# A change to a kernel

A Trainium2 kernel in Tile. Each change is traced through the code before it is run; then its result is given, and at the end why.

## The inputs

From the reference program:

~~~python
D_MODEL = 1024
BATCH = 1
SEQ = 512
DEPTH = 2
CTX_LEN = 256
GRID_W = 64
HEAD_DIM = 64
N_HEADS = D_MODEL // HEAD_DIM
A_GROUPS = N_HEADS // 4
B_HEADS = (N_HEADS - A_GROUPS) // 2
C_HEADS = N_HEADS - A_GROUPS - B_HEADS
A_WIDTH = A_GROUPS * HEAD_DIM
B_WIDTH = B_HEADS * HEAD_DIM
C_WIDTH = C_HEADS * HEAD_DIM
MIX_WIDTH = A_WIDTH + B_WIDTH + C_WIDTH
A_CHUNK = 128
WIN_ROWS = 8
WIN_COLS = 16
C_CHUNK = 64
C_CONV = 3
D_FF = ((8 * D_MODEL + 3 * 256 - 1) // (3 * 256)) * 256
N_MOD = 6
ROPE_BASE = 10000.0
EPS = 1e-6
SPLITS = (A_WIDTH, A_WIDTH,
          B_WIDTH, B_WIDTH, B_WIDTH,
          C_WIDTH, C_WIDTH, C_WIDTH, C_WIDTH,
          4 * C_HEADS)
IN_COLS = sum(SPLITS)
kernel_name = 'hybrid_gmlp_natten_mlstm_dit_block'
_drawn_inputs = setup_inputs
def setup_inputs(seed: int = 0) -> dict:
    key = jax.random.key(seed)
    ks = jax.random.split(key, 24)
    f32 = jnp.float32
    nrm = lambda k, shape, s: jax.random.normal(k, shape, f32) * s
    gate_i = nrm(ks[14], (DEPTH, 2, C_HEADS), 0.1)
    gate_f = jnp.linspace(3.0, 6.0, C_HEADS, dtype=f32) + nrm(ks[15], (DEPTH, 2, C_HEADS), 0.1)
    c_gate_b = jnp.stack([gate_i[:, 0], gate_f[:, 0], gate_i[:, 1], gate_f[:, 1]], axis=1)
    return {
        'x': nrm(ks[0], (BATCH, SEQ, D_MODEL), 1.0),
        'c': nrm(ks[1], (BATCH, D_MODEL), 1.0),
        'ctx': nrm(ks[2], (BATCH, CTX_LEN, D_MODEL), 1.0),
        'c_ctx': nrm(ks[3], (D_MODEL,), 1.0),
        'w_mod': nrm(ks[4], (DEPTH, D_MODEL, N_MOD * D_MODEL), 0.5 * D_MODEL ** -0.5),
        'b_mod': nrm(ks[5], (DEPTH, N_MOD * D_MODEL), 0.02),
        'norm1_g': 1.0 + nrm(ks[6], (DEPTH, D_MODEL), 0.02),
        'w_in': nrm(ks[7], (DEPTH, D_MODEL, IN_COLS), D_MODEL ** -0.5),
        'a_ln_g': 1.0 + nrm(ks[8], (DEPTH, A_GROUPS, HEAD_DIM), 0.02),
        'a_ln_b': nrm(ks[9], (DEPTH, A_GROUPS, HEAD_DIM), 0.02),
        'a_ws': nrm(ks[10], (DEPTH, A_GROUPS, A_CHUNK, A_CHUNK), A_CHUNK ** -0.5),
        'a_bs': 1.0 + nrm(ks[11], (DEPTH, A_GROUPS, A_CHUNK), 0.02),
        'b_rpb': nrm(ks[12], (DEPTH, B_HEADS, 2 * WIN_ROWS - 1, 2 * WIN_COLS - 1), 0.02),
        'c_conv_w': nrm(ks[13], (DEPTH, C_CONV, 2 * C_WIDTH), C_CONV ** -0.5),
        'c_conv_b': nrm(ks[16], (DEPTH, 2 * C_WIDTH), 0.02),
        'c_gate_b': c_gate_b,
        'w_out': nrm(ks[17], (DEPTH, MIX_WIDTH, D_MODEL), MIX_WIDTH ** -0.5),
        'norm2_g': 1.0 + nrm(ks[18], (DEPTH, D_MODEL), 0.02),
        'w_gate': nrm(ks[19], (DEPTH, D_MODEL, D_FF), D_MODEL ** -0.5),
        'w_up': nrm(ks[20], (DEPTH, D_MODEL, D_FF), D_MODEL ** -0.5),
        'w_down': nrm(ks[21], (DEPTH, D_FF, D_MODEL), D_FF ** -0.5),
        'final_g': 1.0 + nrm(ks[22], (D_MODEL,), 0.02),
    }
def setup_inputs(seed=0):
    import zlib
    import numpy as np
    out = dict(_drawn_inputs(seed))
    spreads = {}
    factors = {'a_ln_g': 24.559,
     'a_ln_b': 22.07,
     'a_bs': 23.591,
     'b_rpb': 200.0,
     'norm2_g': 4.895,
     'final_g': 23.353,
     'ctx': 2.739,
     'c_conv_b': 3.986}
    for name, (base, spread) in spreads.items():
        noise = np.random.default_rng([zlib.crc32(name.encode()), seed]).standard_normal(out[name].shape)
        drawn = base * np.exp(spread * noise) if base else spread * noise
        out[name] = __import__('jax').numpy.asarray(drawn.astype(out[name].dtype))
    for name, factor in factors.items():
        out[name] = (out[name] * factor).astype(out[name].dtype)
    return out
~~~

## The kernel

This version passes the check below. Parts that the changes do not touch are left out, as marked.

~~~python
from contextlib import ExitStack
import numpy as np
import concourse.bass as bass
import concourse.tile as tile
from concourse import mybir
from concourse._compat import with_exitstack
F32 = mybir.dt.float32
F32R = mybir.dt.float32r
AF = mybir.ActivationFunctionType
ALU = mybir.AluOpType
AX = mybir.AxisListType
PSUM = bass.MemoryType.PSUM
DRAM = bass.MemoryType.DRAM
D = 1024
KD = 8
NL = 512
NC = 256
EPS = 1e-6
ZU = 780
NSMALL = 48 + 8 + 8 + 18 + 6 + 24 + 8
C_ID, C_ONE, C_SUM, C_COS, C_SIN, C_SEL, NCONST = 0, 128, 129, 131, 643, 1155, 1219
FF_PIECES = [(0, 8), (8, 8), (16, 6)]
FF0_PIECES = [(f, 2) for f in range(0, 22, 2)]
HN = 384
KORD = [0, 2, 4, 6, 1, 3, 5, 7]
XA = (3, 7)
TRAIL = [(7, 1), (7, 1), (4, 2), (4, 2)]
HOLD = 2
FILL_MIX, FILL_FF = 2, 1
ORDERS = (
# ... lines 31 to 38 left out
FWD, BWD = [0, 1, 2, 3, 4, 5], [1, 0, 5, 4, 3, 2]
@with_exitstack
def tile_backbone(ctx: ExitStack, tc: tile.TileContext, A, out):
    nc = tc.nc
    te, ve, ac, gp, sp = nc.tensor, nc.vector, nc.scalar, nc.gpsimd, nc.sync
    const = ctx.enter_context(tc.tile_pool(name="const", bufs=1))
    par = ctx.enter_context(tc.tile_pool(name="par", bufs=1))
    hyp = ctx.enter_context(tc.tile_pool(name="hy", bufs=1))
    wraw = ctx.enter_context(tc.tile_pool(name="wraw", bufs=4))
    whl = ctx.enter_context(tc.tile_pool(name="whl", bufs=3))
    zc = ctx.enter_context(tc.tile_pool(name="zc", bufs=18))
    za = ctx.enter_context(tc.tile_pool(name="za", bufs=7))
    wk = ctx.enter_context(tc.tile_pool(name="wk", bufs=9))
    tok = ctx.enter_context(tc.tile_pool(name="tok", bufs=1))
    st = ctx.enter_context(tc.tile_pool(name="st", bufs=3))
    mm = ctx.enter_context(tc.tile_pool(name="mm", bufs=3, space=PSUM))
    mx = ctx.enter_context(tc.tile_pool(name="mx", bufs=4, space=PSUM))
    md = ctx.enter_context(tc.tile_pool(name="md", bufs=1, space=PSUM))
    drp = ctx.enter_context(tc.tile_pool(name="drp", bufs=1, space=DRAM))
    cst = const.tile([128, C_SEL], F32, name="cst")
# ... lines 59 to 64 left out
    sel = const.tile([128, 64], F32R, name="sel")
    selp = const.tile([128, 2, 6, 64], F32R, name="selp")
    eps_c = const.tile([128, 1], F32, name="eps_c")
    ve.memset(eps_c, EPS)
    def late_consts():
        link(sp.dma_start(out=cst[:, C_COS:C_SEL], in_=A["consts"][:, C_COS:C_SEL]))
        raw = wkt("selraw")[:, 0:64]
        link(sp.dma_start(out=raw, in_=A["consts"][:, C_SEL:NCONST]))
        ve.tensor_copy(out=sel, in_=raw)
        ve.tensor_copy(
            out=selp,
            in_=raw.rearrange("p (d s) -> p d s", d=2)[:, :, 0:6]
            .unsqueeze(3).to_broadcast([128, 2, 6, 64]),
        )
    scr = const.tile([128, 1], F32, name="scr")
    def preload(func, prev=()):
        i = ac.activation(out=scr, in_=eps_c, func=func)
        tc.keep_in_program_order(i)
        for j in prev:
            after(i, j)
    def pst(pool, name="ps"):
        return pool.tile([128, 512], F32, tag="ps", name=name)
    def wkt(name="wk"):
        return wk.tile([128, 512], F32, tag="wk", name=name)
    def small(n, name="sm"):
        return st.tile([128, n], F32, tag="sm%d" % n, name=name)
    def zct(name, dt=F32):
        return zc.tile([128, ZU], dt, tag="z", name=name)
    def zat(name, dt=F32):
        return za.tile([128, 768], dt, tag="z", name=name)
    def split(hi, lo, src):
        ac.activation(out=hi, in_=src, func=AF.Copy)
        ve.tensor_tensor(out=lo, in0=src, in1=hi.bitcast(F32), op=ALU.subtract)
# ... lines 98 to 101 left out
    def link(i):
        if chain[0] is not None:
            after(i, chain[0])
            chain[0] = i
    def wload(src):
        n = src.shape[-1]
        raw = wraw.tile([128, 1024], F32, tag="w", name="wraw")
        link(sp.dma_start(out=raw[:, 0:n], in_=src))
        hi = whl.tile([128, 1024], F32R, tag="whi", name="whi")
        lo = whl.tile([128, 1024], F32R, tag="wlo", name="wlo")
        ac.activation(out=hi[:, 0:n], in_=raw[:, 0:n], func=AF.Copy)
        ve.tensor_tensor(out=lo[:, 0:n], in0=raw[:, 0:n], in1=hi[:, 0:n].bitcast(F32), op=ALU.subtract)
        return hi, lo
    def after(m, prev):
        tc.add_manual_dep(
            m.ins, prev.ins.name,
            mybir.DependencyInfo(mybir.DependencyClass.NoSync, mybir.DependencyReason.DATA), reason="psum group order")
    def dense(w, nk, parts, pool, ncol=128, share=None):
        hi, lo = w
        pss = []
        for i, (_, _, T) in enumerate(parts):
# ... lines 123 to 145 left out
        for _ in range(min(len(fill), fill_rate[0])):
# ... lines 147 to 151 left out
    def mod_tile(l):
        return par.tile([128, 48, 2], F32, tag="modT%d" % l, name="modT")
# ... lines 154 to 156 left out
        first = None
# ... lines 158 to 181 left out
    c_all = const.tile([128, 2, D], F32, name="c_all")
    def mod_steps(l, vs, single=False):
        modT, sm = mods[l], smalls[l]
        nts = {v: 1 if l == 1 and v >= 2 else 2 for v in vs}
        if single:
            items = [(v, i, (t,)) for v in vs for i in range(KD) for t in range(nts[v])]
        else:
            items = [(v, i, range(nts[v])) for v in vs for i in range(KD)]
        def step(v, i, ts):
            raw = wraw.tile([128, D], F32, tag="w", name="wmod")
            (gp if single else sp).dma_start(out=raw, in_=A["w_mod"][l, v, i])
            nt = nts[v]
            for t in ts:
                ve.scalar_tensor_tensor(
                    out=wraw.tile([128, D], F32, tag="w", name="junk") if t < ts[-1] else raw, in0=raw, scalar=1.0, in1=c_all[:, t, :], op0=ALU.mult, op1=ALU.mult,
                    accum_out=modT[:, v * 8 + i, t:t + 1])
            if i == KD - 1 and ts[-1] == nt - 1:
                rows = modT[:, v * 8:v * 8 + 8, 0:nt]
                ve.tensor_tensor(
                    out=rows, in0=rows, in1=sm["bmod"][:, v * 8:v * 8 + 8].unsqueeze(2).to_broadcast([128, 8, nt]), op=ALU.add)
                if v in (1, 4):
                    dst, ng = (a1s[l], sm["n1"]) if v == 1 else (a2s[l], sm["n2"])
                    ve.scalar_tensor_tensor(
                        out=dst[:, :, 0:nt], in0=rows, scalar=1.0, in1=ng.unsqueeze(2).to_broadcast([128, 8, nt]),
                        op0=ALU.add, op1=ALU.mult)
        return [lambda a=a: step(*a) for a in items]
    def load_small(l):
        t = par.tile([128, NSMALL], F32, tag="small%d" % l, name="small")
        link(sp.dma_start(out=t, in_=A["small"][l]))
        o, v = 0, {}
        for n, w in (("bmod", 48), ("n1", 8), ("n2", 8), ("cw", 18), ("cb", 6), ("gb", 24), ("fg", 8)):
            v[n] = t[:, o:o + w]
            o += w
        return v
    class Sumsq:
        def __init__(self, T, eng):
            self.T, self.eng, self.n = T, eng, 0
            self.acc = self.tmp("cs", "sqacc")
        def tmp(self, tag, name):
            if self.T > 390:
                return wkt(name)
            return wk.tile([128, 390], F32, tag=tag, name=name, bufs=2)
        def add(self, xk):
            T, acc = self.T, self.acc
            if self.n == 0:
                ac.activation(out=acc[:, 0:T], in_=xk, func=AF.Square)
            else:
                sq = self.tmp("bias", "sq")
                ac.activation(out=sq[:, 0:T], in_=xk, func=AF.Square)
                (ve if self.n == KD - 1 else self.eng).tensor_tensor(
                    out=acc[:, 0:T], in0=acc[:, 0:T], in1=sq[:, 0:T], op=ALU.add)
            self.n += 1
        def finish(self, tag, bcast=True):
            ps = pst(mx, "msps")
            for i in range(self.T // 128):
                te.matmul(out=ps[:, i:i + 1], lhsT=self.acc[:, i * 128:(i + 1) * 128], rhs=one_col)
            return rms_bc(ps, self.T, tag, bcast)
    def rms_bc(ps, T, tag, bcast=True):
# ... lines 240 to 242 left out
        ve.reciprocal(out=r[:, 0:nt], in_=r[:, 0:nt])
# ... lines 244 to 250 left out
        bc = wkt("rb")[:, 0:T] if T > 390 else wk.tile([128, 390], F32, tag="cs", name="rb", bufs=2)[:, 0:T]
        ac.activation(out=bc, in_=bp[:, 0:T], func=AF.Copy)
        return bc
    def modulate(k, xk, bc, T, hi, lo, a_t, modT, shrow, s, second):
        if second:
            t = wk.tile([128, 390], F32, tag="bias", name="hn", bufs=2)[:, 0:T]
        else:
            t = wkt("hn")[:, 0:T]
        sh = modT[:, shrow * 8 + k, s:s + 1]
        sc = a_t[:, k, s:s + 1]
        ve.scalar_tensor_tensor(out=t, in0=xk, scalar=sc, in1=bc, op0=ALU.mult, op1=ALU.mult)
        ia = ac.activation(out=hi, in_=t, func=AF.Identity, bias=sh)
        iv = ve.scalar_tensor_tensor(out=lo, in0=t, scalar=sh, in1=hi.bitcast(F32), op0=ALU.add, op1=ALU.subtract)
        return ia, iv
    def hy_tiles(lat, ctxp):
        t = {}
        if lat:
            t["lh"] = hyp.tile([128, KD, NL], F32R, tag="lh", name="lh")
            t["ll"] = hyp.tile([128, KD, NL], F32R, tag="ll", name="ll")
        if ctxp:
            t["ch"] = hyp.tile([128, KD, NC], F32R, tag="ch", name="ch")
            t["cl"] = hyp.tile([128, KD, NC], F32R, tag="cl", name="cl")
        return t
    def x_tiles():
        return [(zat if k < 7 else zct)("x%d" % k) for k in range(KD)]
    c_act = zat("c_act")[:, 0:KD * 32].rearrange("p (k s) -> p k s", k=KD)
    gp.memset(c_act, 0.0)
    xd = drp.tile([KD, 128, 768], F32, name="xd")
    x = [zct("x%d" % k) for k in range(KD)]
    c_in = const.tile([128, KD, 2], F32, name="c_in")
    sp.dma_start(out=c_in, in_=A["cond"])
    silu_c = ac.activation(out=c_act[:, :, 0:2], in_=c_in, func=AF.Silu)
    after(ac.activation(out=scr, in_=eps_c, func=AF.Sqrt), silu_c)
    ss = small(6, "ss")
    for toks in ((2, 3, 4, 5), (0, 1)):
        raws = []
        for i in toks:
            if i in (5, 0, 1):
                raw = whl.tile([128, 1024], F32, tag="whi", name="xraw")
            else:
                raw = wraw.tile([128, 1024], F32, tag="w", name="xraw")
# ... lines 292 to 294 left out
            xsq = whl.tile([128, 1024], F32, tag="wlo", name="xsq")
# ... lines 296 to 310 left out
    a1s = [par.tile([128, KD, 2], F32, tag="a1_%d" % l, name="a1") for l in range(2)]
    a2s = [par.tile([128, KD, 2], F32, tag="a2_%d" % l, name="a2") for l in range(2)]
    def norm1_begin(l, h, x, stream, ssq=None):
        s, o, T, m = (("l", 256, NL, 0), ("c", 0, NC, 1))[stream]
        h["b" + s] = rms_bc(ss[:, o // 128:], T, s) if l == 0 else ssq.finish(s)
        h[s + "h"] = hyp.tile([128, KD, T], F32R, tag=s + "h", name=s + "h")
        h[s + "l"] = hyp.tile([128, KD, T], F32R, tag=s + "l", name=s + "l")
    def norm1_k(l, h, x, stream, k):
        s, o, T, m = (("l", 256, NL, 0), ("c", 0, NC, 1))[stream]
        return modulate(k, x[k][:, o:o + T], h["b" + s], T, h[s + "h"][:, k, :], h[s + "l"][:, k, :], a1s[l], mods[l], 0, m, stream)
    def park(l, x):
        o, T = (256, NL) if l else (0, 768)
        return [lambda k=k: sp.dma_start(out=xd[k, :, o:o + T], in_=x[k][:, o:o + T]) for k in range(KD)]
    def finish(x, hf, fg, ssq):
        xo = 256 + 256 * hf
        banks = [[pst(mm if 2 * i + g < 3 else mx, "fps") for g in range(2)] for i in range(2)]
        def flip(k):
            xg = wkt("xg")[:, 0:256]
            ac.activation(out=xg, in_=x[k][:, xo:xo + 256], func=AF.Copy, scale=fg[:, k:k + 1])
            for i in range(2):
                te.transpose(
                    out=banks[i][k // 4][:, (k % 4) * 128:(k % 4 + 1) * 128], in_=xg[:, i * 128:(i + 1) * 128],
                    identity=ident)
# ... lines 334 to 345 left out
    def parts_of(h):
        return ((lambda k: h["lh"][:, k, :], lambda k: h["ll"][:, k, :], NL),
                (lambda k: h["ch"][:, k, :], lambda k: h["cl"][:, k, :], NC))
    def wave(src, specs, res, pre=None, early=False):
        pss = [[pst(mm, "wps") for _ in parts[:1]] + [pst(mx, "wps") for _ in parts[1:]] for parts in specs]
        n = 128 * len(specs)
# ... lines 352 to 371 left out
    def wave_b(l, h):
        pl, pc = parts_of(h)
        return A["win_wave"][l], [[pl, pc], [pl, pc], [pl] if l else [pl, pc]]
# ... lines 375 to 394 left out
    for _ in wv:
# ... lines 396 to 403 left out
    for l in range(2):
        last = l == 1
# ... lines 406 to 414 left out
        def do_mods():
            for f in mixmods:
                f()
                yield
        def tokslice(nm, k, i):
            if i < 2:
                return h["c" + nm][:, k, i * 128:(i + 1) * 128]
            return h["l" + nm][:, k, (i - 2) * 128:(i - 1) * 128]
        def win_block(c0):
            return wload(A["win_blk"][l, c0 // 128])
        def transposes(dst, src, chunks):
            groups = []
            ctxc = [c for c in chunks if c < 2]
            latc = [c for c in chunks if c >= 2]
            for g in (ctxc, latc):
                if not g:
                    continue
                ps = pst(mx, "trps")
                for i, c in enumerate(g):
                    te.transpose(out=ps[:, i * 128:(i + 1) * 128], in_=src(c), identity=ident)
                dst(g, ps)
        bq_t, held_b = [None] * 3, []
        def flush_b():
            while held_b:
                held_b.pop(0)()
        def do_B(p):
# ... lines 441 to 444 left out
                    def pre(k):
                        for stream in (0, 1):
                            norm1_k(l, h, x, stream, k)
# ... lines 448 to 480 left out
            for j in range(2):
                b = wk.tile([128, 390], F32, tag="bias", name="bias", bufs=2)
# ... lines 483 to 487 left out
            def chained():
                prev = [None]
                def mm_(*args, **kw):
                    m = te.matmul(*args, **kw)
                    if prev[0] is not None:
                        after(m, prev[0])
                    prev[0] = m
                return mm_
# ... lines 496 to 554 left out
            def put_mid(m):
                return lambda ops: ve.tensor_copy(
                    out=r3[:, :, 8 + 16 * m:24 + 16 * m], in_=ops[:, 0:128].rearrange("p (r i) -> p r i", r=8))
            def put_edge(ops):
                for e, cc in enumerate((0, 56)):
                    ve.tensor_copy(
                        out=r3[:, :, cc:cc + 8], in_=ops[:, 64 * e:64 * e + 64].rearrange("p (r i) -> p r i", r=8))
            def put_ctx(i):
                return lambda ops: ve.tensor_copy(out=res[:, 128 * i:128 * i + 128], in_=ops[:, 0:128])
# ... lines 564 to 596 left out
        R = {}
        def do_Crows():
# ... lines 599 to 612 left out
            ve.tensor_tensor(out=f64v, in0=f64v, in1=fa, op=ALU.subtract)
            def to_rows(src, name):
                t = zct(name)
                for g, (c0, n) in enumerate(((0, 4), (4, 2))):
                    ps = pst(mx, "rowps")
                    for c in range(n):
                        te.transpose(out=ps[0:64, c * 128:(c + 1) * 128], in_=src[:, c0 + c, :], identity=ident)
                    ac.activation(out=t[0:64, c0 * 128:(c0 + n) * 128], in_=ps[0:64, 0:n * 128], func=AF.Copy)
                return t
# ... lines 622 to 626 left out
            mst = tok.tile([64, 6], F32, tag="mst", name="mst")
            gp.memset(mst, 0.0)
            mla = tok.tile([64, 6], F32, tag="mla", name="mla")
            gp.memset(mla, 0.0)
            def seg(t, d, c):
                if d == 0:
                    return t[0:6, c * 128:(c + 1) * 128]
                e = c * 128 - 1
                return t[32:38, c * 128 + 127:(e if e >= 0 else None):-1]
            def lastc(t, d, c):
                return t[0:6, c * 128 + 127:c * 128 + 128] if d == 0 else t[32:38, c * 128:c * 128 + 1]
# ... lines 638 to 672 left out
            apr = tok.tile([64, 6], F32, tag="apr", name="apr")
            ve.tensor_tensor(out=apr, in0=mst, in1=mla, op=ALU.subtract)
            ac.activation(out=apr, in_=apr, func=AF.Exp)
            def hl_rows(r, name):
                t = zct(name, F32R)
                ac.activation(out=t[0:64, 0:768], in_=r[0:64, 0:768], func=AF.Copy)
                ve.tensor_tensor(out=t[64:128, 0:768], in0=r[0:64, 0:768], in1=t[0:64, 0:768].bitcast(F32), op=ALU.subtract)
                return t
            mhl = hl_rows(rM, "mhl")
            whlr = hl_rows(rW, "whlr")
            def to_tok(r, name):
                t = tok.tile([128, 6, 12], F32, tag=name, name=name)
                ps = pst(mx, "tokps")
                for c in range(6):
                    te.transpose(out=ps[:, c * 64:(c + 1) * 64], in_=r[0:64, c * 128:(c + 1) * 128], identity=ident[0:64, 0:64])
                ac.activation(
                    out=t.rearrange("p c (d r) -> p c d r", d=2),
                    in_=ps[:, 0:384].rearrange("p (c d r) -> p c d r", c=6, d=2)[:, :, :, 0:6], func=AF.Copy)
                return t
# ... lines 692 to 695 left out
            apb = tok.tile([128, 6, 6], F32, tag="apb", name="apb")
# ... lines 697 to 723 left out
        def do_C(p):
# ... lines 725 to 765 left out
            for d, order in enumerate((FWD, BWD)):
# ... lines 767 to 781 left out
                cs = wk.tile([128, 390], F32, tag="cs", name="cs", bufs=2)
# ... lines 783 to 818 left out
                prev = None
                def acc(j, c, hf, lhsT, rhs, start, stop):
                    nonlocal prev
                    m = te.matmul(
                        out=banks[j][64 * hf:64 * hf + 64, c * 65:(c + 1) * 65], lhsT=lhsT, rhs=rhs,
                        start=start, stop=stop, skip_group_check=True)
                    if prev is not None:
                        after(m, prev)
                    prev = m
# ... lines 828 to 932 left out
        def do_o():
            for p in range(3):
                w = win_block(2816 + 128 * p)
                o_u = zat("og")
                for ps, (o, T) in zip(dense(w, KD, latc, mm), lat_off):
                    ac.activation(out=o_u[:, o:o + T], in_=ps, func=AF.Tanh, scale=0.5)
                og.append(o_u)
                yield
# ... lines 941 to 957 left out
        if last:
            groups = [("l", 0, 256, 0), ("l", 256, 256, 0)]
            yA = (hyp.tile([128, KD, NC], F32R, tag="ch", name="yAh"), hyp.tile([128, KD, NC], F32R, tag="cl", name="yAl"))
            yB = [[zct("yB", F32R) for _ in range(3)] for _ in range(2)]
            def yv(g, k, w):
                if g[1] == 0:
                    return yA[w][:, k, :]
                return yB[w][k // 3][:, (k % 3) * 256:(k % 3 + 1) * 256]
# ... lines 966 to 968 left out
            def yv(g, k, w):
                return yt[g[0] + "hl"[w]][:, k, :]
        def goff(g):
            return g[1] + (256 if g[0] == "l" else 0)
        def put_y(k, src, mul):
            for g in groups:
                hi, lo = yv(g, k, 0), yv(g, k, 1)
                s = src[:, goff(g):goff(g) + g[2]]
                if mul == 1.0:
                    split(hi, lo, s)
                else:
                    ac.activation(out=hi, in_=s, func=AF.Copy, scale=mul)
                    ve.scalar_tensor_tensor(out=lo, in0=s, scalar=mul, in1=hi.bitcast(F32), op0=ALU.mult, op1=ALU.subtract)
# ... lines 982 to 984 left out
            def fin(g, ps, p=p):
                o, n = g[0] * 128, len(g) * 128
                ve.scalar_tensor_tensor(
                    out=og[p][:, o:o + n], in0=og[p][:, o:o + n], scalar=1.0, in1=ps[:, 0:n], op0=ALU.add, op1=ALU.mult)
# ... lines 989 to 998 left out
        def hpart(t, g):
            s, o, T, _ = g
            return (lambda k: t[s + "h"][:, k, o:o + T], lambda k: t[s + "l"][:, k, o:o + T], T)
        def xsl(k, g):
            o = g[1] + (256 if g[0] == "l" else 0)
            return x[k][:, o:o + g[2]]
        whole = [("l", 0, NL, 0)] if last else groups
        def resid(pss, k, row, gs):
            for ps, g in zip(pss, gs):
                xs = xsl(k, g)
                ve.scalar_tensor_tensor(
                    out=xs, in0=ps, scalar=modT[:, row * 8 + k, g[3]:g[3] + 1], in1=xs, op0=ALU.mult, op1=ALU.add)
        h2 = {}
        def lagged(load, nk, part, row, done, tr, pos, eng=gp, between=None):
            ga, gb = groups
            ssq = [Sumsq(g[2], eng) for g in groups]
            held = {}
            def go(k, w, gi, pool):
                g = groups[gi]
                resid(dense(w, nk, [part(g)], pool), k, row, [g])
                ssq[gi].add(xsl(k, g))
            for k in range(KD):
                w = load(k)
                go(k, w, 0, mm)
                if k < KD - tr:
                    go(k, w, 1, md)
                elif k >= KD - HOLD:
                    held[k] = w
            if pos == 0:
                done(ga, ssq[0])
            rest = sorted(held) + [k for k in range(KD - tr, KD) if k not in held]
            for n, k in enumerate(rest):
                go(k, held.pop(k) if k in held else load(k), 1, (md, mx)[n % 2])
                if n == pos - 1:
                    done(ga, ssq[0])
                if between is not None:
                    between()
            done(gb, ssq[1])
        def norm2(g, ssq):
            s, o, T, m = g
            if o == 0:
                for c_ in "hl":
                    h2[s + c_] = hyp.tile([128, KD, NL if s == "l" else NC], F32R, tag=s + c_, name="h2" + s + c_)
            bc = ssq.finish(s if not last else "lc"[o // 256])
            def step(k):
                modulate(k, xsl(k, g), bc, T, h2[s + "h"][:, k, o:o + T], h2[s + "l"][:, k, o:o + T], a2s[l], modT, 3, m, g is groups[1])
            steps2.append(step)
        steps2 = []
        O, hf = {}, []
        def norm2_seven(g, ssq):
            s, o, T, m = g
            n = 10 if m == 0 else 5
            th = hyp.tile([128, n, HN], F32R, tag=s + "h", name="o" + s + "h")
            tl = hyp.tile([128, n, HN], F32R, tag=s + "l", name="o" + s + "l")
# ... lines 1053 to 1056 left out
            def step(k):
                v = hf[k][:, 512 * m:512 * m + T]
                ve.scalar_tensor_tensor(
                    out=v, in0=xsl(k, g), scalar=a2s[l][:, k, m:m + 1], in1=bc, op0=ALU.mult, op1=ALU.mult)
                ac.activation(out=v, in_=v, func=AF.Identity, bias=modT[:, 3 * 8 + k, m:m + 1])
                if m == 0:
                    split(th[:, k, :], tl[:, k, :], hf[k][:, 0:HN])
                    O["B%d1" % (1 + k % 2), k // 2] = (th[:, k, :], tl[:, k, :])
            steps2.extend(lambda k=k: step(k) for k in range(KD))
        def some_steps(n):
            for _ in range(min(n, len(steps2))):
                steps2.pop(0)()
        n1, n2 = slice(0, HN), slice(HN, 2 * HN)
        tsum = {}
        def token_sums(j):
            e, o = hf[2 * j], hf[2 * j + 1]
            t, t2 = tsum[j] = [zct("t") for _ in range(2)]
            ve.tensor_tensor(out=t[:, n1], in0=e[:, n2], in1=e[:, n1], op=ALU.subtract)
            ve.tensor_tensor(out=t[:, n2], in0=o[:, n2], in1=t[:, n1], op=ALU.subtract)
            ve.tensor_tensor(out=t2[:, n1], in0=o[:, n2], in1=e[:, n2], op=ALU.subtract)
            ve.tensor_tensor(out=t2[:, n2], in0=o[:, n1], in1=t[:, n2], op=ALU.subtract)
        def operands(j, which):
            (lh_, ll_), (ch_, cl_) = O["l"], O["c"]
            for ops, t in zip((("T1", "T2"), ("T3", "T4")), tsum[j]):
                if ops[0] != which:
                    continue
                if j == 3 and which == "T3":
                    o3 = zct("o3", F32R)
                    split(o3[:, n1], o3[:, n2], t[:, n1])
                    O["T3", j] = (o3[:, n1], o3[:, n2])
                    split(ch_[:, 4, :], cl_[:, 4, :], t[:, n2])
                    O["T4", j] = (ch_[:, 4, :], cl_[:, 4, :])
                    continue
                if j == 0 and ops[0] == "T1":
                    hi, lo = [u[:, 8:10, :].rearrange("p a b -> p (a b)") for u in (lh_, ll_)]
                else:
                    hi, lo = [zct(nm, F32R)[:, 0:2 * HN] for nm in ("oh", "ol")]
                split(hi, lo, t[:, 0:2 * HN])
                for i, nm in enumerate(ops):
                    q = slice(i * HN, (i + 1) * HN)
                    O[nm, j] = (hi[:, q], lo[:, q])
            if which == "T3":
                split(ch_[:, j, :], cl_[:, j, :], hf[2 * j + 1][:, n2])
                O["B22", j] = (ch_[:, j, :], cl_[:, j, :])
        PROD = {"P1": ("B11", 0), "P2": ("B21", 512), "P6": ("T2", 0), "P5": ("T1", 512),
                "P7": ("T3", 0), "P4": ("T4", 512), "P3": ("B22", 0)}
        pin, store = [None], {}
        def tiles(pr):
            if pr not in store:
                store[pr] = [[zct(nm, F32R) for _ in range(2)] for nm in ("gh", "gl")]
            return store[pr]
        class Unit:
            def __init__(self, up, pr, g):
                self.up, self.pr, self.g = up, pr, g
                self.w = {}
            def load(self):
                self.a, self.b = [wraw.tile([128, 1024], F32, tag="w", name="wraw") for _ in range(2)]
                for t, f in ((self.a, 2 * self.pr), (self.b, 2 * self.pr + 1)):
                    sp.dma_start(out=t, in_=A["w_seven"][self.up, f])
            def split_w(self, keys, srcs):
                hi = whl.tile([128, 1024], F32R, tag="whi", name="whi")
                lo = whl.tile([128, 1024], F32R, tag="wlo", name="wlo")
                c = 0
                for src in srcs:
                    n = src.shape[-1]
                    split(hi[:, c:c + n], lo[:, c:c + n], src)
                    c += n
                for kk in keys:
                    self.w[kk] = (hi, lo)
            def w1(self):
                self.load()
                self.split_w(("P1", "P2"), [self.a])
            def sums(self):
                a, b = self.a, self.b
                self.s1, self.s2 = wkt("s1"), wkt("s2")
                ve.tensor_tensor(out=self.s1, in0=b[:, 0:512], in1=b[:, 512:1024], op=ALU.add)
                ve.tensor_tensor(out=self.s2, in0=self.s1, in1=a[:, 0:512], op=ALU.subtract)
                ve.tensor_tensor(out=b[:, 0:512], in0=a[:, 0:512], in1=b[:, 0:512], op=ALU.subtract)
            def w2(self):
                self.split_w(("P6", "P5"), [self.s2, self.s1])
            def w3(self):
                self.split_w(("P7", "P4"), [self.b])
            def w4(self):
                s4 = self.a[:, 512:1024]
                ve.tensor_tensor(out=s4, in0=s4, in1=self.s2, op=ALU.subtract)
                self.split_w(("P3",), [s4])
            def prod(self, nm, ps, js=range(4), start=True):
                op, c0 = PROD[nm]
                hi, lo = self.w[nm]
                for j in js:
                    c = slice(c0 + 128 * j, c0 + 128 * j + 128)
                    for wi, (wt, wh) in enumerate(((hi, 0), (hi, 1), (lo, 0))):
                        m = te.matmul(
                            out=ps[:, 0:HN], lhsT=wt[:, c], rhs=O[op, j][wh], start=(start and j == 0 and wi == 0),
                            stop=(j == 3 and wi == 2), skip_group_check=True)
                        if pin[0] is not None:
                            after(m, pin[0])
                            pin[0] = None
                pin[0] = m
                last_pe[0] = m
            def spot(self, q):
                if q not in self.g:
                    self.g[q] = wkt("gate")[:, 0:HN]
                return self.g[q]
            def snap(self, ps, q, tag):
                if tag is not None and (self.up or q == 0):
                    d = wk.tile([128, 390], F32, tag=tag, name="sn", bufs=2)[:, 0:HN]
                else:
                    d = wkt("sn")[:, 0:HN] if self.up else self.spot(q)
                ac.activation(out=d, in_=ps[:, 0:HN], func=AF.Copy)
                return d
            def put(self, q, d, ps):
                g = self.spot(q)
                if d is not None:
                    ve.tensor_tensor(out=d if self.up else g, in0=d, in1=ps[:, 0:HN], op=ALU.add)
                if not self.up:
                    ac.activation(out=g, in_=ps[:, 0:HN] if d is None else g, func=AF.Silu)
                    return
                ve.tensor_tensor(out=g, in0=g, in1=ps[:, 0:HN] if d is None else d, op=ALU.mult)
                th, tl = [t[q // 2][:, (q % 2) * HN:(q % 2) * HN + HN] for t in tiles(self.pr)]
                split(th, tl, g)
            def banks1(self):
                self.X, self.Y = pst(mm, "X"), pst(mx, "Y")
            def snap1(self):
                self.d1 = self.snap(self.X, 0, "cs")
            def fin1(self):
                self.put(0, self.d1, self.Y)
            def snap2(self):
                self.d2 = self.snap(self.X, 1, "bias")
            def snap5(self):
                self.d5 = self.snap(self.Z, 3, None)
            def fin22(self):
                self.put(3, self.d5, self.X)
            def stage1(self):
                self.w1()
                self.banks1()
                self.prod("P1", self.X)
                self.snap1()
                self.prod("P2", self.Y)
            def stage2a(self):
                self.prod("P6", self.X, start=False)
                self.snap2()
                self.Z = pst(mx, "Z")
                self.prod("P5", self.Z)
                self.snap5()
            def stage2b(self):
                self.w3()
                self.prod("P7", self.X, start=False)
                self.fin22()
            def stage3(self):
                self.w4()
                self.prod("P4", self.X, start=False)
                self.put(2, None, self.X)
                self.prod("P3", self.Z, start=False)
                self.put(1, self.d2, self.Z)
        def feed(n):
            for _ in range(min(n, len(fill))):
                fill.pop(0)()
        def ffn_seven():
            pairs = [p for f0, nf in FF0_PIECES for p in range(f0 // 2, (f0 + nf) // 2)]
            units = []
            for pr in pairs:
                g = {}
                units += [Unit(0, pr, g), Unit(1, pr, g)]
            def down(pi):
                f0, nf = FF0_PIECES[pi]
                gh, gl = [], []
                for pr in range(f0 // 2, (f0 + nf) // 2):
                    gh += store[pr][0]
                    gl += store[pr][1]
                def gpart(g):
                    o, T = (0, 512) if g[0] == "l" else (512, 256)
                    return (lambda k: gh[k][:, o:o + T], lambda k: gl[k][:, o:o + T], T)
                cache = {}
                def dload(k):
                    if k // 4 not in cache:
                        cache[k // 4] = wload(A["w_dn0_%d" % pi][k // 4])
                    c = (k % 4) * nf * 128
                    return [t[:, c:c + nf * 128] for t in cache[k // 4]]
                return nf, gpart, dload
            u0, u1 = units[:2]
            for u in (u0, u1):
                u.w1()
                u.banks1()
            for u in (u0, u1):
                u.sums()
            some_steps(KD)
            for j in range(4):
                for u in (u0, u1):
                    u.prod("P1", u.X, [j])
                if j == 3:
                    for u in (u0, u1):
                        u.snap1()
                for u in (u0, u1):
                    u.prod("P2", u.Y, [j])
            token_sums(0)
            for u in (u0, u1):
                u.w2()
                u.Z = pst(mx, "Z")
            for j in range(4):
                if j < 3:
                    token_sums(j + 1)
                operands(j, "T1")
                if j:
                    operands(j - 1, "T3")
                for nm, at in (("P6", "X"), ("P5", "Z")):
                    for u in (u0, u1):
                        u.prod(nm, getattr(u, at), [j], start=(nm == "P5"))
            operands(3, "T3")
            for u in (u0, u1):
                u.fin1()
                u.snap2()
            for u in (u0, u1):
                u.snap5()
            for u in (u0, u1):
                u.w3()
                u.prod("P7", u.X, start=False)
                u.fin22()
            units[2].stage1()
            u0.stage3()
            u1.stage3()
            units[2].sums()
            units[2].w2()
# ... lines 1280 to 1282 left out
            for pi in range(len(FF0_PIECES)):
                nf = FF0_PIECES[pi][1]
                if pi:
                    for i in range(nf):
# ... lines 1287 to 1292 left out
                        if nxt is not None:
                            nxt.stage1()
                            nxt.sums()
                            nxt.w2()
                        u.stage3()
                        if nxt is not None:
                            nxt.fin1()
                    if nxt is not None:
                        nxt.stage2a()
# ... lines 1302 to 1310 left out
                else:
                    feed(len(fill))
                    def done(g, ssq):
                        norm1_begin(1, h_next, x, groups.index(g), ssq)
                    preload(AF.Sqrt)
                    lagged(dload, nf, gpart, 5, done, *TRAIL[1], eng=gp)
        preload(AF.Sqrt, tabled)
        fill.extend(mod_steps(l, (3, 4) if last else (5,)))
        fill_rate[0] = 1
        lagged(lambda k: wload(A["w_out"][l, k]), KD,
               lambda g: (lambda k: yv(g, k, 0), lambda k: yv(g, k, 1), g[2]), 2, norm2 if last else norm2_seven,
               *TRAIL[2 * l], between=None if last else lambda: some_steps(2))
        h_next = {}
        if not last:
            feed(len(fill))
            fill.extend(mod_steps(1, range(3), True))
            fill_rate[0] = 0
            some_steps(KD if len(steps2) > KD else 0)
            pin[0] = None
            ffn_seven()
            continue
        hp2 = [hpart(h2, g) for g in groups]
        feed(len(fill))
# ... lines 1334 to 1336 left out
        for pi, (f0, nf) in enumerate(FF_PIECES):
# ... lines 1338 to 1342 left out
            for fi in range(nf):
# ... lines 1344 to 1365 left out
                gl.append(tl)
            def gpart(g):
                o, T = g[1] + (256 if g[0] == "l" else 0), g[2]
                return (lambda k: gh[k][:, o:o + T], lambda k: gl[k][:, o:o + T], T)
            def dload(k):
                return wload(A["w_down%d" % pi][l, k])
            if pi < len(FF_PIECES) - 1:
                for k in range(KD):
                    resid(dense(dload(k), nf, [gpart(g) for g in whole], mm if k % 2 == 0 else mx), k, 5, whole)
            else:
                def done(g, ssq):
                    if last:
                        finish(x, groups.index(g), sm["fg"], ssq)
                    else:
                        norm1_begin(1, h_next, x, groups.index(g), ssq)
# ... lines 1381 to 1390 left out
        pos = (tt // 64 if d < 32 else tt % 64).astype(np.float32)
# ... lines 1392 to 1400 left out
def _bias_layout(b_rpb):
    L, H = b_rpb.shape[:2]
# ... lines 1403 to 1422 left out
def _feat(a, n):
    return np.swapaxes(a.reshape(a.shape[:-1] + (n, 128)), -1, -2)
def layout(inputs):
    I = {k: np.asarray(v) for k, v in inputs.items()}
    L = 2
# ... lines 1428 to 1439 left out
    def blocks(w):
        return w.reshape(L, w.shape[1] // 128, 128, w.shape[2] // 128, 128).transpose(0, 3, 2, 1, 4).reshape(
            L, w.shape[2] // 128, 128, w.shape[1])
    def ksplit(w, nk):
        n = w.shape[1] // (128 * nk)
        return w.reshape(L, n, nk, 128, w.shape[2]).transpose(0, 1, 3, 2, 4).reshape(L, n, 128, nk * w.shape[2])
# ... lines 1446 to 1462 left out
def kernel(**inputs):
# ... lines 1464 to 1467 left out
    aps = {
        k: nc.dram_tensor("in_" + k, a.shape, mybir.dt.from_np(a.dtype), kind="ExternalInput").ap()
        for k, a in arrays.items()
    }
    out = nc.dram_tensor("out_0", (1, NL, D), F32, kind="ExternalOutput").ap()
# ... lines 1473 to 1477 left out
~~~

## The check

Each version is built for the chip and then run in the instruction-level simulator with its race detector on. The run must end, and the outputs must be finite and agree with the reference within bounds. A version can fail by a data race, a semaphore race, a deadlock, NaN or inf, wrong values, a read of memory that it has not written, or a refusal by the build. The simulator fills memory that was never written with NaN and refuses most reads of bytes that still belong to an earlier tile. Tile gives a tile its slot at its first write; tiles of one tag take their slots in the order in which the code first writes them, while other ready work may be reordered; a deadlock over slots is found when the kernel is built.

## Change 1, to the kernel above

~~~diff
--- before.py
+++ after.py
@@ -1009,7 +1009,7 @@
                 ve.scalar_tensor_tensor(
                     out=xs, in0=ps, scalar=modT[:, row * 8 + k, g[3]:g[3] + 1], in1=xs, op0=ALU.mult, op1=ALU.add)
         h2 = {}
-        def lagged(load, nk, part, row, done, tr, pos, eng=gp, between=None):
+        def lagged(load, nk, part, row, done, tr, pos, eng=gp, between=None, ahead=None):
             ga, gb = groups
             ssq = [Sumsq(g[2], eng) for g in groups]
             held = {}
@@ -1027,12 +1027,18 @@
             if pos == 0:
                 done(ga, ssq[0])
             rest = sorted(held) + [k for k in range(KD - tr, KD) if k not in held]
+            nxt = None
             for n, k in enumerate(rest):
-                go(k, held.pop(k) if k in held else load(k), 1, (md, mx)[n % 2])
+                go(k, held.pop(k) if k in held else nxt or load(k), 1, (md, mx)[n % 2])
+                nxt = None
                 if n == pos - 1:
                     done(ga, ssq[0])
                 if between is not None:
+                    if n + 1 < len(rest) and rest[n + 1] not in held:
+                        nxt = load(rest[n + 1])
                     between()
+            if ahead is not None:
+                ahead()
             done(gb, ssq[1])
         def norm2(g, ssq):
             s, o, T, m = g
@@ -1068,36 +1074,45 @@
                 steps2.pop(0)()
         n1, n2 = slice(0, HN), slice(HN, 2 * HN)
         tsum = {}
-        def token_sums(j):
+        def pair_tile(wide):
+            if wide:
+                t = zct("t")
+                return [t[:, n1], t[:, n2]], [t[:, 0:2 * HN]]
+            t = [wkt("t")[:, 0:HN] for _ in range(2)]
+            return t, t
+        def round_off(names, j, srcs, dst):
+            hi, lo = dst
+            c = 0
+            for src in srcs:
+                q = slice(c, c + src.shape[-1])
+                split(hi[:, q], lo[:, q], src)
+                c += src.shape[-1]
+            for i, nm in enumerate(names):
+                q = slice(i * HN, (i + 1) * HN)
+                O[nm, j] = (hi[:, q], lo[:, q])
+        def out_pair():
+            return [zct(nm, F32R)[:, 0:2 * HN] for nm in ("oh", "ol")]
+        def sums_12(j):
             e, o = hf[2 * j], hf[2 * j + 1]
-            t, t2 = tsum[j] = [zct("t") for _ in range(2)]
-            ve.tensor_tensor(out=t[:, n1], in0=e[:, n2], in1=e[:, n1], op=ALU.subtract)
-            ve.tensor_tensor(out=t[:, n2], in0=o[:, n2], in1=t[:, n1], op=ALU.subtract)
-            ve.tensor_tensor(out=t2[:, n1], in0=o[:, n2], in1=e[:, n2], op=ALU.subtract)
-            ve.tensor_tensor(out=t2[:, n2], in0=o[:, n1], in1=t[:, n2], op=ALU.subtract)
-        def operands(j, which):
-            (lh_, ll_), (ch_, cl_) = O["l"], O["c"]
-            for ops, t in zip((("T1", "T2"), ("T3", "T4")), tsum[j]):
-                if ops[0] != which:
-                    continue
-                if j == 3 and which == "T3":
-                    o3 = zct("o3", F32R)
-                    split(o3[:, n1], o3[:, n2], t[:, n1])
-                    O["T3", j] = (o3[:, n1], o3[:, n2])
-                    split(ch_[:, 4, :], cl_[:, 4, :], t[:, n2])
-                    O["T4", j] = (ch_[:, 4, :], cl_[:, 4, :])
-                    continue
-                if j == 0 and ops[0] == "T1":
-                    hi, lo = [u[:, 8:10, :].rearrange("p a b -> p (a b)") for u in (lh_, ll_)]
-                else:
-                    hi, lo = [zct(nm, F32R)[:, 0:2 * HN] for nm in ("oh", "ol")]
-                split(hi, lo, t[:, 0:2 * HN])
-                for i, nm in enumerate(ops):
-                    q = slice(i * HN, (i + 1) * HN)
-                    O[nm, j] = (hi[:, q], lo[:, q])
-            if which == "T3":
-                split(ch_[:, j, :], cl_[:, j, :], hf[2 * j + 1][:, n2])
-                O["B22", j] = (ch_[:, j, :], cl_[:, j, :])
+            t, _ = tsum[j] = pair_tile(j < 3)
+            ve.tensor_tensor(out=t[0], in0=e[:, n2], in1=e[:, n1], op=ALU.subtract)
+            ve.tensor_tensor(out=t[1], in0=o[:, n2], in1=t[0], op=ALU.subtract)
+        def operands_12(j):
+            dst = [O["l"][w][:, 8:10, :].rearrange("p a b -> p (a b)") for w in (0, 1)] if j == 0 else out_pair()
+            round_off(("T1", "T2"), j, tsum[j][1], dst)
+        def operands_34(j):
+            e, o = hf[2 * j], hf[2 * j + 1]
+            ch_, cl_ = O["c"]
+            t, srcs = pair_tile(j > 0)
+            ve.tensor_tensor(out=t[0], in0=o[:, n2], in1=e[:, n2], op=ALU.subtract)
+            ve.tensor_tensor(out=t[1], in0=o[:, n1], in1=tsum[j][0][1], op=ALU.subtract)
+            if j == 3:
+                o3 = zct("o3", F32R)
+                round_off(("T3",), j, [t[0]], (o3[:, n1], o3[:, n2]))
+                round_off(("T4",), j, [t[1]], (ch_[:, 4, :], cl_[:, 4, :]))
+            else:
+                round_off(("T3", "T4"), j, srcs, out_pair())
+            round_off(("B22",), j, [o[:, n2]], (ch_[:, j, :], cl_[:, j, :]))
         PROD = {"P1": ("B11", 0), "P2": ("B21", 512), "P6": ("T2", 0), "P5": ("T1", 512),
                 "P7": ("T3", 0), "P4": ("T4", 512), "P3": ("B22", 0)}
         pin, store = [None], {}
@@ -1128,18 +1143,17 @@
                 self.split_w(("P1", "P2"), [self.a])
             def sums(self):
                 a, b = self.a, self.b
-                self.s1, self.s2 = wkt("s1"), wkt("s2")
+                self.s1, self.s2, self.s4 = wkt("s1"), wkt("s2"), wkt("s4")
                 ve.tensor_tensor(out=self.s1, in0=b[:, 0:512], in1=b[:, 512:1024], op=ALU.add)
                 ve.tensor_tensor(out=self.s2, in0=self.s1, in1=a[:, 0:512], op=ALU.subtract)
                 ve.tensor_tensor(out=b[:, 0:512], in0=a[:, 0:512], in1=b[:, 0:512], op=ALU.subtract)
+                ve.tensor_tensor(out=self.s4, in0=a[:, 512:1024], in1=self.s2, op=ALU.subtract)
             def w2(self):
                 self.split_w(("P6", "P5"), [self.s2, self.s1])
             def w3(self):
                 self.split_w(("P7", "P4"), [self.b])
             def w4(self):
-                s4 = self.a[:, 512:1024]
-                ve.tensor_tensor(out=s4, in0=s4, in1=self.s2, op=ALU.subtract)
-                self.split_w(("P3",), [s4])
+                self.split_w(("P3",), [self.s4])
             def prod(self, nm, ps, js=range(4), start=True):
                 op, c0 = PROD[nm]
                 hi, lo = self.w[nm]
@@ -1203,21 +1217,35 @@
                 self.w3()
                 self.prod("P7", self.X, start=False)
                 self.fin22()
-            def stage3(self):
+            def stage3(self, z_first=False):
                 self.w4()
-                self.prod("P4", self.X, start=False)
-                self.put(2, None, self.X)
-                self.prod("P3", self.Z, start=False)
-                self.put(1, self.d2, self.Z)
+                for z in (z_first, not z_first):
+                    if z:
+                        self.prod("P3", self.Z, start=False)
+                        self.put(1, self.d2, self.Z)
+                    else:
+                        self.prod("P4", self.X, start=False)
+                        self.put(2, None, self.X)
         def feed(n):
             for _ in range(min(n, len(fill))):
                 fill.pop(0)()
+        units, first = [], []
+        def unit_ahead():
+            for pr in range(11):
+                g = {}
+                units.extend([Unit(0, pr, g), Unit(1, pr, g)])
+            first.extend(units[:2])
+            for u in first:
+                u.w1()
+                u.banks1()
+            for u in first:
+                u.sums()
+            some_steps(KD)
+            pin[0] = None
+            for nm, at in (("P1", "X"), ("P2", "Y")):
+                for u in first:
+                    u.prod(nm, getattr(u, at), [0])
         def ffn_seven():
-            pairs = [p for f0, nf in FF0_PIECES for p in range(f0 // 2, (f0 + nf) // 2)]
-            units = []
-            for pr in pairs:
-                g = {}
-                units += [Unit(0, pr, g), Unit(1, pr, g)]
             def down(pi):
                 f0, nf = FF0_PIECES[pi]
                 gh, gl = [], []
@@ -1234,45 +1262,42 @@
                     c = (k % 4) * nf * 128
                     return [t[:, c:c + nf * 128] for t in cache[k // 4]]
                 return nf, gpart, dload
-            u0, u1 = units[:2]
-            for u in (u0, u1):
-                u.w1()
-                u.banks1()
-            for u in (u0, u1):
-                u.sums()
-            some_steps(KD)
-            for j in range(4):
-                for u in (u0, u1):
+            u0, u1 = first
+            some_steps(2)
+            sums_12(0)
+            for j in range(1, 4):
+                for u in first:
                     u.prod("P1", u.X, [j])
                 if j == 3:
-                    for u in (u0, u1):
+                    for u in first:
                         u.snap1()
-                for u in (u0, u1):
+                for u in first:
                     u.prod("P2", u.Y, [j])
-            token_sums(0)
-            for u in (u0, u1):
+            for u in first:
                 u.w2()
                 u.Z = pst(mx, "Z")
             for j in range(4):
                 if j < 3:
-                    token_sums(j + 1)
-                operands(j, "T1")
-                if j:
-                    operands(j - 1, "T3")
+                    some_steps(2)
+                    sums_12(j + 1)
+                operands_12(j)
                 for nm, at in (("P6", "X"), ("P5", "Z")):
-                    for u in (u0, u1):
+                    for u in first:
                         u.prod(nm, getattr(u, at), [j], start=(nm == "P5"))
-            operands(3, "T3")
-            for u in (u0, u1):
-                u.fin1()
-                u.snap2()
-            for u in (u0, u1):
-                u.snap5()
-            for u in (u0, u1):
+            for j in range(4):
+                operands_34(j)
+                if j == 1:
+                    for u in first:
+                        u.fin1()
+                        u.snap2()
+                    for u in first:
+                        u.snap5()
+            for u in first:
                 u.w3()
+            units[2].stage1()
+            for u in first:
                 u.prod("P7", u.X, start=False)
                 u.fin22()
-            units[2].stage1()
             u0.stage3()
             u1.stage3()
             units[2].sums()
@@ -1294,7 +1319,7 @@
                             nxt.stage1()
                             nxt.sums()
                             nxt.w2()
-                        u.stage3()
+                        u.stage3(nxt is None)
                         if nxt is not None:
                             nxt.fin1()
                     if nxt is not None:
@@ -1313,20 +1338,18 @@
                     def done(g, ssq):
                         norm1_begin(1, h_next, x, groups.index(g), ssq)
                     preload(AF.Sqrt)
-                    lagged(dload, nf, gpart, 5, done, *TRAIL[1], eng=gp)
+                    lagged(dload, nf, gpart, 5, done, *TRAIL[1], eng=ve)
         preload(AF.Sqrt, tabled)
         fill.extend(mod_steps(l, (3, 4) if last else (5,)))
         fill_rate[0] = 1
         lagged(lambda k: wload(A["w_out"][l, k]), KD,
                lambda g: (lambda k: yv(g, k, 0), lambda k: yv(g, k, 1), g[2]), 2, norm2 if last else norm2_seven,
-               *TRAIL[2 * l], between=None if last else lambda: some_steps(2))
+               *TRAIL[2 * l], between=None if last else lambda: some_steps(2), ahead=None if last else unit_ahead)
         h_next = {}
         if not last:
             feed(len(fill))
             fill.extend(mod_steps(1, range(3), True))
             fill_rate[0] = 0
-            some_steps(KD if len(steps2) > KD else 0)
-            pin[0] = None
             ffn_seven()
             continue
         hp2 = [hpart(h2, g) for g in groups]
~~~

### Trace

1. The hunks in order.
 - `lagged` gains `ahead` and a prefetch `nxt = load(rest[n + 1])`: tags `w`, `whi`, `wlo`.
 - `token_sums`/`operands` become `sums_12`, `operands_12` and `operands_34`; tags zc `z` (18 slots), wk `wk` (9 slots), tiles `O["l"]`, `O["c"]`.
 - `sums` makes a third wk tile, `s4`; `w4` splits that instead of `self.a[:, 512:1024]`.
 - `stage3(z_first)` may swap the P4 and P3 halves.
 - `unit_ahead` emits the first two units' `w1`, `banks1`, `sums` and j=0 products before `done(gb, ...)`.
 - `ffn_seven` is re-ordered, with `units[2].stage1()` before P7.
 - The loop passes `z_first` for the last unit; the last `lagged` uses `eng=ve`; `some_steps(...)` and `pin[0] = None` leave the outer loop.

2. Prefetch. Layer 0 uses `TRAIL[0] = (7, 1)`, so `rest` = [6, 7, 1, 2, 3, 4, 5]. At n=0, 7 is still in `held`, so nothing loads. At n=1, `held` is empty and k=1 loads; at n=2, `go(1)` takes `nxt`. At n=6, `n + 1 < len(rest)` is false. One prefetched pair lives at a time, within three `whi` slots. Callers without `between` never set `nxt`. Closed by `nxt = None` after each `go`.

3. Do the j=0 products in `unit_ahead` have operands? `done(ga)` at n=0 queues eight steps; `between` at n=0..3 runs all eight. The m=0 steps set `O["B%d1" % (1 + k % 2), k // 2]`, giving B11 and B21 for j=0..3. Assuming the first group is the "l" one (its line is left out), the names and bytes exist.

4. Second group. `done(gb)` queues eight more steps. `ffn_seven` runs 2, then 2 before each of `sums_12(1..3)`: 8 in all. `sums_12(j)` reads `hf[2j]`, `hf[2j+1]` over `n2`, just after steps 2j and 2j+1. `O["c"]` is first read in `operands_34`, after `done(gb)`. Closed.

5. PSUM. X0, X1 hold two of three mm slots; Y0, Y1 two of four mx. `ssq.finish` for gb takes `msps`, and part of `rms_bc` is left out; two mx slots remain for it. Z0, Z1 then fill mx to four. `units[2].stage1()` needs a Y, and `u.fin1()` at j==1 has read Y0, Y1. X takes the third mm slot. This closes on the printed lines.

6. wraw, four slots: a and b of two units. `units[2].load()` needs two. `sums` now makes the last read of `a`, and `w3` of `b`, both emitted before. `whl`: w3_0, w3_1 and units[2].w1 fill three; w4_0 takes units[2]'s slot after its P2. Closed.

7. Tag `cs`, two slots: gb's `acc`, gb's `rb`, then d1_0, d1_1. `snap1` comes after only two gb steps, so d1_1 needs the slot of `rb` while six steps remain. Can those steps run? They write existing `hf` in place from `x`, `rb`, `a2s` and `modT`, and wait neither on later PE work nor on d1_1. Other ready work may pass the blocked snap, so `rb` is released. No cycle here.

8. Tag `wk`, nine slots. After `unit_ahead`: six (s1, s2, s4 twice). `w2` frees s1 and s2. `sums_12(3)` adds two, worst 8. `operands_34(0)` adds two more: s4×2, t3×2, t0×2 = 6, then g0, g1, g3, and `sn` tenth. The t0 pair is released by its own split, emitted earlier, if that split's zc outputs get slots. In the main loop: g0, g1, g3, s4 of u, three of nxt, then g2: 8. This depends on zc only.

9. Tag zc, 18 slots. `x_tiles` puts x7 in zc (`zat if k < 7 else zct`) and the other seven fill za. The tile creation of `hf` is left out in `norm2_seven`; with za full of x and each `hf` 768 wide, zc is the printed pool of that width with room: 8. As a check on the old code under this reading: the persistent set is x7 1, T1/T2 6, T3/T4 6, o3 1, store 4 = 18, exactly `bufs=18`.

10. New sequence.
 - Start: x7 + hf 8 = 9.
 - `sums_12(0..2)`: `pair_tile(j < 3)` gives three zc tiles, 12. Each stays, because `operands_34` reads `tsum[j][0][1]`. All eight `hf` also stay, because `operands_34` reads `e` and `o` again.
 - `operands_12(1..3)`: `out_pair()` thrice, 18. Full. (j=0 goes to `O["l"]`, j=3's sums to wk.)

11. `operands_34(0)`: sums in wk. Writing them ends t0 and hf0, so the two `out_pair` tiles fit; B22 then ends hf1. Live: x7, hf2..7, t1, t2, 6 + 2 = 17. `operands_34(1)`: `pair_tile(True)` takes the 18th; the sums end t1 and hf2, `out_pair` takes those two, the split ends t, B22 ends hf3. Live: x7 1, hf4..7 4, t2 1, T1/T2 6, T3/T4 4 = 16.

12. At j == 1 comes `u.fin1()`. For u1, `put(0, ...)` ends in `split(th, tl, g)` with `tiles(self.pr)` and q=0: the first writes of gh[0] and gl[0]. Two zc slots: 18, full. (gh[1], gl[1] come with q=2 or 3.)

13. `operands_34(2)` then starts with `pair_tile(j > 0)`, a zc tile first written by `ve.tensor_tensor(out=t[0], in0=o[:, n2], in1=e[:, n2], ...)`. It is the 19th. What can free a slot first?
 - hf4 and hf5 are last read by this very call; t2 by its `t[1]`; hf6 and hf7 by `operands_34(3)`.
 - T1..T4 pairs are read by every later unit's `prod`.
 - gh[0], gl[0] are read by `down`; x7 by the residual of `down`.
 Each release lies behind this write. First writes of one tag keep code order, so t cannot pass gh[0] and gl[0]. The old `token_sums` read each even `hf` and both sums early and had 14 live before the store tiles, so it did not meet this.

14. Remaining places. `z_first` swaps two independent halves: P4 on X, P3 on Z, with `d2` and `s4` ready. `eng=ve` adds on the engine that already did the last add. `s4 = a[:, 512:1024] - s2` reads SBUF only, a legal VectorE operand pair.

15. Weighing. The PSUM, whl, wraw and wk counts close, and every operand has a writer. The one fault is the zc count of 19 against 18 at `operands_34(2)`, certain on every schedule if all eight `hf` tiles lie in zc. That allocation line is left out, but the careful use of wk for t3 and for t of `operands_34(0)` fits a pool that is full there. The forecast is a slot deadlock found when the kernel is built.

Verdict before the run: it deadlocks (chance of passing: 33 in 100).

### Result

The version deadlocked.

~~~text
DeadlockException: Deadlock detected!
Tile t_5060 (needed by I-5061, InstTensorTensor from kernel.py::1107) is waiting for a slot of tag 'z' of pool 'zc' (bufs=18); all of that tag's slots are held by gh_5048, gl_5050, hf_4559, hf_4560, hf_4561, hf_4562, oh_4962, oh_4986, oh_5002, oh_5024, oh_5035, ol_4963, ol_4987, ol_5003, ol_5025, ol_5036, t_4959, x7_4166.
Tile wmod_5376 (needed by I-5377, InstDMACopy from kernel.py::192) is waiting for a slot of tag 'w' of pool 'wraw' (bufs=4); all of that tag's slots are held by wraw_5087, wraw_5088, wraw_5265, wraw_5338.
Tile whi_5185 (needed by I-5187, InstActivation from kernel.py::96) is waiting for a slot of tag 'whi' (without tag= or offset=, a tile's tag is its name) of pool 'whl' (bufs=3); all of that tag's slots are held by whi_5079, whi_5083, whi_5153.
If the tiles on a line above must be live at the same time, raise bufs= for their tag or give some of them another tag.
  line 1496, in kernel: with tile.TileContext(nc) as tc:
~~~

## Trying a fix

Step 13 found it: `t_5060` is the 19th tile of `zc`, asked for by `operands_34(2)` while `gh_5048` and `gl_5050` hold two of 18 slots. Writing them after that call suffices; the `whl` and `wraw` lines likely follow from the same stall.

~~~diff
--- before.py
+++ after.py
@@ -1287,5 +1287,5 @@
             for j in range(4):
                 operands_34(j)
-                if j == 1:
+                if j == 2:
                     for u in first:
                         u.fin1()
~~~

`operands_34(2)` starts at 16 and peaks at 17, leaving 15. `fin1` makes 17; `operands_34(3)` takes `t`, 18, and its first sum frees hf6 for `o3`. The end is 16, then 18 with the second store tiles. `wk` peaks at about 8, and the Y banks are still freed before `units[2].stage1()`. The exact fit at 18 and left-out lines are the risk, as is a hidden second fault. Chance of passing: 80 in 100.

The patched version passed the check.

The run confirms that `fin1` at `j == 2` removes the slot deadlock and that no second fault stops the check; the patched version was not run on a chip. The patch cures the fault for the check. It gives up one `operands_34` call's worth of earliness, also for `u0.fin1()`, `snap2` and `snap5`, which take no `zc` slot. Placing the up unit's `fin1` behind the loop would, by the count, do as well.

## Why change 1 failed

Tile decides the case: first writes of one tag keep the order of the code, so a short-lived tile cannot pass a long-lived one written before it, even when the short-lived one would free slots. Before the change, `u.fin1()` stood behind `operands(3, "T3")`. The first stores to `gh` and `gl` therefore came after the last operand tile, and no `hf` release lay behind them.

On a chip. The build stops while the instructions are being ordered, so no program exists and nothing reaches a chip.

The trace in hindsight. Step 13 decided it, on the counts of steps 10 to 12. Step 9 placed `hf` in `zc` by inference, because the lines of `norm2_seven` that allocate it are left out; the message confirms it for the four `hf` tiles that it lists. Step 14's `z_first` and `eng=ve` also stand in the patched version, which passed. Steps 5 and 7 rest partly on the left-out lines of `rms_bc`; the message names no `ps`, `wk` or `cs` wait.

To carry over. When a change moves the first write of a long-lived tile ahead of those of other tiles of the same tag, count the held slots at each later first write. Where all are held, check that some release can happen without that write and without any first write of the tag after it. A release that merely stands later in the code may still come in time.
